# A change to a kernel

A Trainium2 kernel in raw Bass. Each change is traced through the code before it is run; then its result is given, and at the end why.

## The inputs

From the reference program:

~~~python
D_MODEL = 1024
BATCH = 1
SEQ = 256
DEPTH = 2
A_HEADS = 16
A_KV_HEADS = 4
A_HEAD_DIM = 64
A_REP = A_HEADS // A_KV_HEADS
IDX_HEADS = 8
IDX_DIM = 64
IDX_TOPK_MAX = 256
Q_BLOCK = 128
A_Q = A_HEADS * A_HEAD_DIM
A_KV = A_KV_HEADS * A_HEAD_DIM
A_IN = A_Q + 2 * A_KV + IDX_HEADS * IDX_DIM + IDX_DIM + IDX_HEADS
A_SPLITS = (A_Q, A_Q + A_KV, A_Q + 2 * A_KV, A_Q + 2 * A_KV + IDX_HEADS * IDX_DIM,
            A_Q + 2 * A_KV + IDX_HEADS * IDX_DIM + IDX_DIM)
B_HEADS = 4
B_DK = D_MODEL // 2 // B_HEADS
B_DV = D_MODEL // B_HEADS
B_GATE_RANK = 16
B_GATE_TAU = 16.0
B_CHUNK = 64
B_QK = B_HEADS * B_DK
B_V = B_HEADS * B_DV
B_IN = 2 * B_QK + 2 * B_V + B_GATE_RANK
B_SPLITS = (B_QK, 2 * B_QK, 2 * B_QK + B_V, 2 * B_QK + 2 * B_V)
D_FF = 4 * D_MODEL
ROPE_THETA = 500000.0
ROT_DIM = A_HEAD_DIM // 4
LN_EPS = 1e-5
RMS_EPS = 1e-6
DN_ALPHA = (2 * DEPTH) ** 0.25
DN_BETA = (8 * DEPTH) ** -0.25
N_A_LAYERS = (DEPTH + 1) // 2
N_B_LAYERS = DEPTH // 2
DEPTH_2 = 1
def setup_inputs(seed=0):
    out = dict(first_inputs(seed))
    for name, value in second_inputs(seed + 1).items():
        if name != "x":
            out[name + "_2"] = value
    return out
def setup_inputs(seed=0):
    import zlib
    import numpy as np
    out = dict(_drawn_inputs(seed))
    spreads = {}
    factors = {'b_b_a': 4.426,
     'b_g_norm': 8.0,
     'b_fgt_2': 32.856,
     'lam_q1_2': 4.431,
     'lam_k1_2': 3.186,
     'lam_k2_2': 2.822,
     'diff_norm_2': 2.768,
     'b_glu_2': 7.302,
     'conv_dw_b_2': 3.971,
     'conv_ln_g_2': 2.797,
     'conv_ln_b_2': 8.0,
     'b_gate_2': 8.0,
     'ffn_dw_b_2': 3.892}
    for name, (base, spread) in spreads.items():
        noise = np.random.default_rng([zlib.crc32(name.encode()), seed]).standard_normal(out[name].shape)
        drawn = base * np.exp(spread * noise) if base else spread * noise
        out[name] = __import__('jax').numpy.asarray(drawn.astype(out[name].dtype))
    for name, factor in factors.items():
        out[name] = (out[name] * factor).astype(out[name].dtype)
    return out
~~~

## The kernel

This version passes the check below. Parts that the changes do not touch are left out, as marked.

~~~python
import numpy as np
import concourse.bass as bass
from concourse import mybir
from concourse.alu_op_type import AluOpType as ALU
from contextlib import ExitStack
P = 128
S = 256
D = 1024
DB = D // P
RING = 4
UT = 16
UW = UT * P
AHEAD = 3
# ... lines 14 to 17 left out
ALPHA = 4 ** 0.25
# ... lines 19 to 40 left out
U0 = {}
NU = 0
for _name, _n in UNITS:
    U0[_name] = NU
    NU += _n
GLA_FILL = {1: ("gr", 0), 3: ("gr", 1)}
def plan():
    job, last, n = {}, {}, [0]
    def add(name, i=0, unit=None, banks=1):
        job[name, i] = n[0]
        n[0] += banks
        if unit:
            last[U0[unit] + i] = n[0] - 1
    def units(name, count, banks=1):
        for i in range(count):
            add(name, i, name, banks)
    def norm(name, mean=False):
# ... lines 58 to 63 stand in the diff
        add("idx", i)
    add("rope", 3); units("v", 1); add("idx", 4); add("idx", 5)
    add("q", 0, "q"); add("q", 1, "q"); add("rope", 4); add("q", 2, "q"); add("rope", 5)
    add("scores", 0, banks=2); add("q", 3, "q")
    for p in range(1, 8):
# ... lines 69 to 78 stand in the diff
            units("gv", 4)
            for l in range(7):
                if l in GLA_FILL:
                    add(*GLA_FILL[l], GLA_FILL[l][0])
                add("level", l)
            add("gr", 2, "gr"); add("kd", 0); add("kd", 1); add("state", 0); add("state", 1)
            for i in range(4):
# ... lines 86 to 92 stand in the diff
        units(name, COUNT[name])
    add("gate0", 0, "gate0"); add("gate0", 1, "gate0"); add("ya_sq"); add("gate0", 2, "gate0"); add("ya_rstd", 0); add("ya_rstd", 1)
    add("gate0", 3, "gate0"); units("br0", 2, 2); units("gate3", 4); units("br3", 2, 2)
    add("gate1", 0, "gate1"); add("gate1", 1, "gate1"); add("conv_mean"); add("gate1", 2, "gate1"); add("conv_sq")
    add("gate1", 3, "gate1"); add("conv_rstd"); units("br1", 2, 2); units("gate2", 4); units("br2", 2, 2)
# ... lines 98 to 100 left out
    units("fu", FB)
    for i in range(DB):
        add("fd", i)
    for u in range(COUNT["fd"]):
        last[U0["fd"] + u] = job["fd", (UT * u + UT - 1) // FB]
    norm("post_ffn")
# ... lines 107 to 113 stand in the diff
NC = sum(n for _, n in CONSTS)
def shape_constants():
    c = np.zeros((P, NC), np.float32)
    def put(name, a):
        c[:, CC[name]:CC[name] + a.shape[1]] = a
    i = np.arange(P)
# ... lines 120 to 131 left out
    for l in range(6):
        half = 32 >> l
# ... lines 134 to 136 left out
    put("scan", np.broadcast_to((np.arange(S) % 64 != 0).astype(np.float32), (P, S)))
    rot = (i % 64 < 16).astype(np.float32)
    inv = np.float32(500000.0) ** (-np.arange(0, 16, 2, dtype=np.float32) / np.float32(16))
    put("inv", (rot * inv[i % 8])[:, None])
    put("rot", rot[:, None])
    put("norot", 1.0 - rot[:, None])
# ... lines 143 to 148 stand in the diff
    i32 = mybir.dt.int32
    ACT, AX = mybir.ActivationFunctionType, mybir.AxisListType
    ctx = ExitStack()
    with ctx:
        def sem(name):
            return ctx.enter_context(nc.semaphore(name))
        def sbuf(name, shape, dt=f32, where=ctx):
            return where.enter_context(nc.sbuf_tensor(name, shape, dt))
# ... lines 157 to 161 left out
        xh = sbuf("xh", [P, DB, S], f32r)
        xl = sbuf("xl", [P, DB, S], f32r)
# ... lines 164 to 166 left out
        zsum = sbuf("zsum", [P, S])
        dev = sbuf("dev", [P, 8])
        inv = sbuf("inv", [P, 8])
        def const(name, a=0, b=None):
            n = dict(CONSTS)[name]
            return consts[:, CC[name] + a:CC[name] + (n if b is None else b)]
        def vcol(name, i=0):
            return vec[:, COL[name] + i:COL[name] + i + 1]
        ident, ones = const("ident"), const("ones", 0, P)
        lg = [sbuf(f"lg{i}", [P, 2, S]) for i in range(2)]
        pr = [sbuf(f"pr{i}", [P, 2, S]) for i in range(2)]
        pT = [sbuf(f"pT{i}", [P, 4, P]) for i in range(2)]
        nmax = sbuf("nmax", [P, 2, 2])
# ... lines 180 to 185 stand in the diff
        (narrow_a, qT, kT, kswap, v_tok, iqT, ikT, cosT, sinT, ang, turns, posi, iw, iwT, work, selbias, rbuf0, rbuf1, rtmp,
         top8, pT2, pT3, sc4, sc5, amax, asum, ainv) = stage(
            ("narrow_a", [P, DB, 136]), ("qT", [P, 8, S]), ("kT", [P, 2, S]), ("kswap", [P, 2, S]),
# ... lines 189 to 221 left out
        lin = [ctx.enter_context(nc.psum_tensor(f"lin{i}", [P, 2, S], f32)) for i in range(RING)]
        att = [ctx.enter_context(nc.psum_tensor(f"att{i}", [P, 512], f32)) for i in range(4)]
        raw_full = [sem(f"raw_full{i}") for i in range(RING)]
        hi_ready = sem("hi_ready")
        lo_ready, pool_lo_ready = sem("lo_ready"), sem("pool_lo_ready")
        job_done = sem("job_done")
        evac = [sem(f"evac{i}") for i in range(RING)]
        x_loaded, consts_loaded, vec_loaded = sem("x_loaded"), sem("consts_loaded"), sem("vec_loaded")
        cols_loaded, iw_rows = sem("cols_loaded"), sem("iw_rows")
        pos_loaded, narrow_a_loaded, gla_loaded = sem("pos_loaded"), sem("narrow_a_loaded"), sem("gla_loaded")
        mix_loaded, mem_loaded, out_stored = sem("mix_loaded"), sem("mem_loaded"), sem("out_stored")
        split_hi, split_lo = sem("split_hi"), sem("split_lo")
        reduced, trig = sem("reduced"), sem("trig")
        roped, kswapped = sem("roped"), sem("kswapped")
        idx_acc = sem("idx_acc")
        lg_ready, neg_ready, exp_done, p_ready = sem("lg_ready"), sem("neg_ready"), sem("exp_done"), sem("p_ready")
        pT_psum, pT_sb, pv_psum, o_done = sem("pT_psum"), sem("pT_sb"), sem("pv_psum"), sem("o_done")
        a_exp, a_inv, a_scaled = sem("a_exp"), sem("a_inv"), sem("a_scaled")
# ... lines 240 to 245 stand in the diff
        gr_tanh, lvl_arg, lvl_exp, lvl_qk, attn_acc = sem("gr_tanh"), sem("lvl_arg"), sem("lvl_exp"), sem("lvl_qk"), sem("attn_acc")
        state_psum, state_ready = sem("state_psum"), sem("state_ready")
        kd_ready, q_decayed, gla_squared, gla_y = sem("kd_ready"), sem("q_decayed"), sem("gla_squared"), sem("gla_y")
        fg_soft, fc_ready = sem("fg_soft"), sem("fc_ready")
        lam_dot, lam_exp = sem("lam_dot"), sem("lam_exp")
        ya_squared, b_y, b_hi, b_lo = sem("ya_squared"), sem("b_y"), sem("b_hi"), sem("b_lo")
        mixed, conv_done, conv_normed, conv_tanh = sem("mixed"), sem("conv_done"), sem("conv_normed"), sem("conv_tanh")
        ff_tap, ff_conv, ff_tanh, ff_y, ff_hi, ff_lo = sem("ff_tap"), sem("ff_conv"), sem("ff_tanh"), sem("ff_y"), sem("ff_hi"), sem("ff_lo")
        dve_step, act_step = sem("dve_step"), sem("act_step")
        def counts(events):
            n, out = 0, {}
            for name, k in events:
                out[name] = n
                n += k
            return out
# ... lines 261 to 275 stand in the diff
            if u in POOL_LOWS:
                eng.wait_ge(pool_lo_ready, u - POOL_LOWS[0] + 1)
            else:
                eng.wait_ge(lo_ready, per(u + 1 - (len(POOL_LOWS) if u > POOL_LOWS[0] else 0), g, RING))
        def evacuated(eng, j, g=None):
            eng.wait_ge(evac[j % RING], per(j // RING + 1, g, 1))
        def filled(eng, j, g=None):
            eng.wait_ge(job_done, per(j + 1, g, RING))
        class Chain:
            def __init__(self, eng, s):
                self.eng, self.sem, self.n, self.g, self.step = eng, s, 0, None, 0
            def link(self, ins):
                ins.then_inc(self.sem, 1)
                self.n += 1
                self.eng.wait_ge(self.sem, per(self.n, self.g, self.step))
# ... lines 291 to 295 left out
        UNITS_ATT = [("D", j, t) for j in range(4) for t in range(2)] \
# ... lines 297 to 312 left out
        def att_scores(u, m):
            bank, at = (m, 0) if UNITS_ATT[u][0] == "D" else (u % 2, S * m)
# ... lines 315 to 341 left out
        def _(pool):
            def low_part(u):
                pool.wait_ge(hi_ready, u + 1)
                nc.gpsimd.tensor_tensor(wlo[u % RING][:], raw[u % RING][:], whi[u % RING][:].bitcast(f32), ALU.subtract).then_inc(pool_lo_ready, 1)
# ... lines 346 to 357 left out
        def _(pe):
            mm = nc.tensor.matmul
            def bank(j, g=None):
                if j >= RING:
                    evacuated(pe, j - RING, g)
                return lin[j % RING]
            def three(out, w, a, first, last):
                mm(out, w[0], a[0], start=first, stop=False)
                mm(out, w[0], a[1], start=False, stop=False)
                return mm(out, w[1], a[0], start=False, stop=last)
            def tile(u, i, n=1):
                return (whi[u % RING][:, i * P:(i + n) * P], wlo[u % RING][:, i * P:(i + n) * P])
            def arrived(u, g=None):
                low_ready(pe, u, g)
# ... lines 372 to 378 left out
            def unit_first(u, j, event, g=None):
                arrived(u, g)
                o = bank(j, g)
                def with_high(c):
                    pe.wait_ge(split_hi, SPLIT[event] + c + 1)
                    for m in range(2):
                        for k in (2 * c, 2 * c + 1):
                            w = tile(u, m * DB + k)
                            mm(o[:, m, :], w[0], xh[:, k, :], start=m == k == 0, stop=False)
                            mm(o[:, m, :], w[1], xh[:, k, :], start=False, stop=False)
                def with_low(c):
                    have(event, c + 1)
                    for m in range(2):
                        for k in (2 * c, 2 * c + 1):
                            last = mm(o[:, m, :], tile(u, m * DB + k)[0], xl[:, k, :], start=False, stop=m == 1 and k == DB - 1)
                    return last
                with_high(0)
                for c in range(1, 4):
# ... lines 397 to 406 stand in the diff
                last.then_inc(job_done, 1)
            def unit_tok(u, j):
                arrived(u)
                o = bank(j)
# ... lines 411 to 414 left out
                last.then_inc(job_done, 1)
# ... lines 416 to 423 left out
            def ups(name, event=None):
                for i in range(COUNT[name]):
                    if event and i == 0:
                        unit_first(U0[name], JOB[name, 0], event)
                    else:
                        unit_up(U0[name] + i, JOB[name, i])
            def have(event, n=4):
                pe.wait_ge(split_lo, SPLIT[event] + n)
            def keep_warm(n):
                for _ in range(n):
                    mm(att[0][:, 0:P], ident, ident, start=True, stop=True)
            def token_sum(o, col, block, first, last, width=P):
                flat = o[:].rearrange("p a s -> p (a s)")
                for t in range(2):
                    ins = mm(flat[:, (col + t) * width:(col + t + 1) * width], block[:, t * P:(t + 1) * P], ones[:, 0:width],
                             start=first and t == 0, stop=last and t == 1)
                return ins
            def square_sum(name, blocks=DB):
# ... lines 442 to 450 left out
                last.then_inc(job_done, 1)
            def spread(name, i=0, heads=1):
                pe.wait_ge(inv_ready, INV[name] + 1)
                o = bank(JOB[name + "_rstd", i])
                for n in range(heads):
                    for t in range(2):
                        col = 2 * (i * heads + n) + t
                        last = mm(o[:, n, t * P:(t + 1) * P], inv[:, col:col + 1].broadcast_to([P, P]), ident, start=True, stop=True)
                last.then_inc(job_done, 1)
            def norm(name, idle=6):
                keep_warm(idle)
                square_sum(name)
                keep_warm(2)
                spread(name)
                keep_warm(11)
            def layer_norm(name):
# ... lines 467 to 473 stand in the diff
                    pe.wait_ge(neg_ready, free_after(u, "FX"))
                for m in range(2):
                    o = att_scores(u, m)
                    w = att_keys(u, m)
                    q = slice((m if t is None else t) * P, (m if t is None else t) * P + P)
# ... lines 479 to 593 left out
            for s in range(8 + 3):
# ... lines 595 to 601 left out
                if 3 <= s:
                    pair_values(s - 3)
# ... lines 604 to 610 stand in the diff
                    up, dn = f"up{layer}{half}", f"dn{layer}{half}"
                    with pe.Fori(0, 2) as g:
                        for i in range(RING):
                            if half == i == 0:
# ... lines 615 to 623 stand in the diff
            ups("gk")
            pe.wait_ge(gla_loaded, 32)
            pe.wait_ge(normed, NORMED["ln1"] + 4)
            o = bank(JOB["alow", 0])
            for k in range(DB):
                last = mm(o[0:16, 0, :], narrow_b[:, k, :], h[:, k, :], start=k == 0, stop=k == DB - 1)
            last.then_inc(job_done, 1)
            evacuated(pe, JOB["alow", 0])
            for i in range(2):
# ... lines 633 to 636 left out
                last.then_inc(job_done, 1)
# ... lines 638 to 678 left out
            for t in range(2):
                for i in range(2):
# ... lines 681 to 693 left out
                    last.then_inc(job_done, 1)
            unit_up(U0["gr"] + 3, JOB["gr", 3])
            o = bank(JOB["gla_sq", 0])
            for hd in range(4):
                pe.wait_ge(gla_squared, hd + 1)
                for b in range(2):
                    last = token_sum(o, 2 * hd, z[:, 2 * hd + b, :], hd == b == 0, hd == 3 and b == 1, 64)
            last.then_inc(job_done, 1)
            keep_warm(3)
# ... lines 703 to 709 stand in the diff
            ups("aq", "mix")
            pe.wait_ge(mix_loaded, 48)
            o = bank(JOB["fg", 0])
            for k in range(DB):
                last = mm(o[0:8, 0, :], narrow_f[:, k, :], z[:, k, :], start=k == 0, stop=k == DB - 1)
            last.then_inc(job_done, 1)
# ... lines 716 to 835 left out
        def _(act):
            f = nc.scalar.activation
            chain = Chain(act, act_step)
            eps_ln, eps_rms, one = const("ln_eps"), const("rms_eps"), const("one")
            def two(t, c):
                return t[:, 2 * c:2 * c + 2, :]
            def high_part(u, g=None, used=None):
                if u >= NU:
                    return
                act.wait_ge(raw_full[u % RING], per(16 * (u // RING + 1), g, 16))
                if u >= RING:
                    act.wait_ge(job_done, per(LAST[u - RING] + 1 if used is None else used, g, RING))
                f(whi[u % RING][:], raw[u % RING][:], ACT.Copy).then_inc(hi_ready, 1)
# ... lines 849 to 851 left out
            def passed(name):
                for i in range(COUNT[name]):
                    high_part(U0[name] + i + AHEAD)
# ... lines 855 to 862 left out
            def squares(name, src, ready, n=4, bias=None):
                for c in range(n):
                    ready(c)
                    if bias is None:
                        last = f(squares_of[c][:], two(src, c), ACT.Square)
                    else:
                        for m in range(2):
                            last = f(squares_of[c][:, m, :], src[:, 2 * c + m, :], ACT.Square, bias=bias(2 * c + m))
                    last.then_inc(squared, 1)
            def deviation(name, over, eps, n=2):
# ... lines 873 to 877 left out
                sums = lin[j % RING][:].rearrange("p a s -> p (a s)")[:, 0:n * width].rearrange("p (n w) -> p n w", w=width)[:, :, 0]
                f(dev[:, 0:n], sums, ACT.Sqrt, scale=1.0 / over, bias=eps).then_inc(evac[j % RING], 1)
            def is_scaled(name):
                return lambda c: act.wait_ge(scaled, SCALED[name] + c + 1) if c < 3 else evacuated(act, JOB[name + "_rstd", 0])
            def is_normed(name):
# ... lines 883 to 890 stand in the diff
                        is_scaled(name)(c)
                        for m in (2 * c, 2 * c + 1):
                            last = f(xh[:, m, :], z[:, m, :], ACT.Identity, bias=bias(m))
# ... lines 894 to 972 left out
            for s in range(8 + 3):
# ... lines 974 to 977 left out
                if 2 <= s < 10:
                    pair_transposed(s - 2)
# ... lines 980 to 986 stand in the diff
                    up, dn = f"up{layer}{half}", f"dn{layer}{half}"
                    base = 8 * (2 * layer + half)
                    with act.Fori(0, 2) as g:
                        for i in range(RING):
                            j = JOB[up, i]
                            high_part(U0[up] + i + AHEAD, g, j)
                            filled(act, j, g)
# ... lines 994 to 1002 stand in the diff
            act.dma_start(w_a2[:], w_a2_d).then_inc(gla_loaded, 16)
            for i in range(2):
# ... lines 1005 to 1009 left out
            f(alow[:], lin[j % RING][0:16, 0, :], ACT.Copy).then_inc(evac[j % RING], 1)
# ... lines 1011 to 1014 left out
            f(decay[:], decay[:], ACT.Ln, bias=one).then_inc(softplus, 1)
            def gla_fill(name, i):
                unit(name, i)
                f(two(rgate, i), lin[JOB[name, i] % RING][:], ACT.Tanh, scale=0.5).then_inc(gr_tanh, 1)
# ... lines 1019 to 1036 left out
            for t in range(2):
                j = JOB["kd", t]
                filled(act, j)
                f(kd_tok[:, t, :], lin[j % RING][:].rearrange("p a s -> p (a s)"), ACT.Copy).then_inc(evac[j % RING], 1)
            for t in range(2):
                for i in range(2):
                    j = JOB["gla_o", 2 * t + i]
                    filled(act, j)
                    f(qk[:, 4 * i:4 * i + 4, t * P:(t + 1) * P], lin[j % RING][:].rearrange("p a (b s) -> p (a b) s", s=P), ACT.Copy).then_inc(evac[j % RING], 1)
            for hd in range(4):
                if hd % 2 == 0:
                    evacuated(act, JOB["gla_o", 2 + hd // 2])
                if hd == 2:
                    evacuated(act, JOB["gla_o", 3])
                f(two(z, hd), two(qk, hd), ACT.Square).then_inc(gla_squared, 1)
# ... lines 1052 to 1058 stand in the diff
            deviation("pre_mix", D, eps_rms)
            act.dma_start(narrow_f[:], narrow_f_d).then_inc(mix_loaded, 16)
            act.dma_start(lamv[:], lam_d.partition_broadcast(P)).then_inc(mix_loaded, 16)
            act.dma_start(bfg[:], b_fgt_d).then_inc(mix_loaded, 16)
            split("mix", z, is_scaled("pre_mix"))
# ... lines 1064 to 1068 left out
            f(fc[:], fc[:], ACT.Ln, bias=one[0:8, :]).then_inc(fg_soft, 1)
# ... lines 1070 to 1219 left out
        def _(dve):
# ... lines 1221 to 1223 left out
            def two(t, c):
                return t[:, 2 * c:2 * c + 2, :]
            def over(row, n=2):
                return row[:, None, :].broadcast_to([P, n, S])
            def psum(j, g=None):
                filled(dve, j, g)
                return lin[j % RING]
            def read_out(ins, j):
                ins.then_inc(evac[j % RING], 1)
            def low_part(u, g=None):
                if u < NU:
                    dve.wait_ge(hi_ready, per(u + 1, g, RING))
                    v.tensor_tensor(wlo[u % RING][:], raw[u % RING][:], whi[u % RING][:].bitcast(f32), ALU.subtract).then_inc(lo_ready, 1)
# ... lines 1237 to 1242 left out
            def inverse(name, n=2):
                for c in PAIRS.get(name, ()):
                    dve.wait_ge(squared, SQUARED[name] + c + 1)
                    sq = squares_of[c]
# ... lines 1247 to 1249 left out
            def center(name, t, width, n=4):
                j = JOB[name + "_mean", 0]
                p = psum(j)
                for c in range(n):
                    ins = v.scalar_tensor_tensor(out=two(t, c), in0=over(p[:, 0, :]), scalar=-1.0 / width, in1=two(t, c), op0=ALU.mult, op1=ALU.add)
                    if c < n - 1:
                        ins.then_inc(centered, 1)
                    else:
                        read_out(ins, j)
            def is_centered(name, n=4):
                dve.wait_ge(centered, CENTERED[name] + n - 1)
                evacuated(dve, JOB[name + "_mean", 0])
            def scale(name, c, src, dst, g_name, i=0):
                j = JOB[name + "_rstd", 0]
                p = psum(j)
                for m in (2 * c, 2 * c + 1):
                    ins = v.scalar_tensor_tensor(out=dst[:, m, :], in0=src[:, m, :], scalar=vcol(g_name, i + m), in1=p[:, 0, :], op0=ALU.mult, op1=ALU.mult)
# ... lines 1267 to 1270 left out
            def layer_norm(name, layer, event, g_name, b_name):
                def bias(m):
                    return vcol(b_name, DB * layer + m)
                def low_biased(c):
                    dve.wait_ge(split_hi, SPLIT[event] + c + 1)
# ... lines 1276 to 1285 stand in the diff
                        low_biased(c - 1)
                if event:
# ... lines 1288 to 1302 left out
            def rms_residual(name, g_name):
# ... lines 1304 to 1306 left out
                for c in range(4):
                    for m in (2 * c, 2 * c + 1):
                        ins = v.scalar_tensor_tensor(out=z[:, m, :], in0=z[:, m, :], scalar=vcol(g_name, m), in1=p[:, 0, :], op0=ALU.mult, op1=ALU.mult)
                        if m == DB - 1:
                            read_out(ins, j)
                            evacuated(dve, j)
                        elif m % 2:
# ... lines 1314 to 1330 stand in the diff
                if u >= 2:
                    dve.wait_ge(exp_done, u - 1)
# ... lines 1333 to 1367 left out
            link(v.tensor_scalar(ang[:], ang[:], const("inv"), None, ALU.mult))
# ... lines 1369 to 1383 left out
            link(v.tensor_scalar(cosT[:], cosT[:], const("rot"), const("norot"), ALU.mult, ALU.add))
# ... lines 1385 to 1397 left out
            for i in range(6):
# ... lines 1399 to 1401 left out
                for n, hd in enumerate(heads):
                    first = i in (0, 2) and n == 0
                    ins = v.scalar_tensor_tensor(out=work[:, t, 0:w], in0=rbuf[i % 2][:, n * w:(n + 1) * w], scalar=iw[:, t, hd:hd + 1],
# ... lines 1405 to 1421 left out
            def pair_neg(p):
                j = JOB["scores", p]
                for e in range(2):
# ... lines 1425 to 1428 left out
                    for m in range(2):
                        w = P * (m + 1)
                        last = v.tensor_tensor_reduce(out=scores[n][:, m, 0:w], in0=lin[(j + e) % RING][:, m, 0:w], in1=selbias[:, m, 0:w],
                                                      scale=-64 ** -0.5, scalar=3.0e38, op0=ALU.add, op1=ALU.min, accum_out=amax[:, n, m:m + 1])
# ... lines 1433 to 1465 left out
            def mlp(layer):
                for half in range(2):
                    up, dn = f"up{layer}{half}", f"dn{layer}{half}"
                    base = 8 * (2 * layer + half)
                    with dve.Fori(0, 2) as g:
                        for i in range(RING):
                            low_part(U0[up] + i + AHEAD, g)
                            evacuated(dve, JOB[up, i], g)
                            v.tensor_tensor(sqr[i % 2][:], relu[i % 2][:], relu[i % 2][:], ALU.mult).then_inc(sqr_done, 1)
# ... lines 1475 to 1494 stand in the diff
            next_low("gk")
            for i in range(2):
                j = JOB["gate_a", i]
                p = psum(j)
# ... lines 1499 to 1512 left out
            def level_args(l):
                half = 32 >> l
# ... lines 1515 to 1520 left out
            def level_pairs(l):
                half = 32 >> l
# ... lines 1523 to 1525 left out
                for side, src in ((0, gkT), (1, gqT)):
                    part = [t.rearrange("p a (n two w) -> p (a n) two w", two=2, w=half)[:, :, side, :] for t in (qk[:, 4 * (l % 2):4 * (l % 2) + 4, :], src[:], decay[:])]
                    ins = v.tensor_tensor(part[0], part[1], part[2], ALU.mult)
# ... lines 1529 to 1583 left out
            for c in (1, 2):
                for i in range(2):
# ... lines 1586 to 1588 left out
                    for n in range(2):
                        hd = 2 * i + n
                        ins = v.scalar_tensor_tensor(out=state[c][:, hd, :], in0=state[c - 1][:, hd, :], scalar=decay[:, hd, c * 64 + 63:c * 64 + 64],
                                                     in1=att[2 * c - 2 + i][:, n * S:(n + 1) * S], op0=ALU.mult, op1=ALU.add)
                    ins.then_inc(state_ready, 1)
            def gated(hd):
                evacuated(dve, JOB["gla_o", hd // 2])
                evacuated(dve, JOB["gla_o", 2 + hd // 2])
                for dv in range(2):
                    m = 2 * hd + dv
                    ins = v.scalar_tensor_tensor(out=rgate[:, m, :], in0=rgate[:, m, :], scalar=vcol("b_g_norm", dv), in1=qk[:, m, :], op0=ALU.mult, op1=ALU.mult)
# ... lines 1600 to 1608 left out
            for hd in range(4):
                j = JOB["gla_rstd", hd // 2]
                p = psum(j)
                if hd % 2:
                    ins = v.scalar_tensor_tensor(out=two(qk, hd), in0=two(rgate, hd), scalar=0.5, in1=over(p[:, 1, :]), op0=ALU.mult, op1=ALU.mult)
                    read_out(ins, j)
                else:
                    ins = v.scalar_tensor_tensor(out=two(qk, hd), in0=two(rgate, hd), scalar=0.5, in1=over(p[:, 0, :]), op0=ALU.mult, op1=ALU.mult)
# ... lines 1617 to 1636 left out
            link(v.tensor_tensor_scan(out=fc[:], data0=const("ones")[0:8, :], data1=fgt[:], initial=0.0, op0=ALU.mult, op1=ALU.add))
# ... lines 1638 to 1643 left out
            def conv_taps(n0, n1):
                for n in range(n0, min(n1, 4 * CONV_K)):
# ... lines 1646 to 1649 left out
                    else:
                        ins = v.scalar_tensor_tensor(out=conv[:, b, :], in0=x, scalar=w, in1=conv[:, b, :], op0=ALU.mult, op1=ALU.add)
# ... lines 1652 to 1669 left out
            def branch_sum(n, b, i, event=None):
                for c in (2 * i, 2 * i + 1):
# ... lines 1672 to 1677 left out
                    else:
                        ins = v.scalar_tensor_tensor(out=two(z, c), in0=t[:], scalar=0.5, in1=two(z, c), op0=ALU.mult, op1=ALU.add)
# ... lines 1680 to 1684 left out
            for s in range(10):
                next_low(*(("c", s) if s < 4 else ("s", s - 4)))
                if s < 4 and s % 2:
# ... lines 1688 to 1691 left out
                    for m in range(2):
                        b = s - 1 + m
                        ins = v.scalar_tensor_tensor(out=upad[:, b, CPAD:], in0=p[:, m, :], scalar=vcol("b_glu_2", b), in1=mtmp[0][:, m, :], op0=ALU.add, op1=ALU.mult)
# ... lines 1695 to 1710 left out
            for i in range(1, 4):
# ... lines 1712 to 1715 left out
                elif i == 3:
                    for c in range(2):
                        j = JOB["ya_rstd", c]
                        p = psum(j)
                        for n in range(2):
                            hd = 2 * c + n
                            ins = v.scalar_tensor_tensor(out=aqT[:, hd, :], in0=aqT[:, hd, :], scalar=hvec[:, 40:41], in1=p[:, n, :], op0=ALU.mult, op1=ALU.mult)
# ... lines 1723 to 1751 left out
            for b in range(4):
                ins = v.scalar_tensor_tensor(out=conv[:, b, :], in0=conv[:, b, :], scalar=vcol("conv_ln_g_2", b), in1=p[:, 0, :], op0=ALU.mult, op1=ALU.mult)
# ... lines 1754 to 1805 left out
            for s in range(FB + 2):
                if s < FB:
# ... lines 1808 to 1810 left out
                    for m in range(2):
                        x, acc, b = fpad[u % 2][:, m, :], fconv[:, u % 2, m, :], FB * m + u
                        link(v.scalar_tensor_tensor(out=acc, in0=x[:, 1:1 + S], scalar=vcol("ffn_dw_2", 2 * FB + b), in1=acc, op0=ALU.mult, op1=ALU.add))
                        ins = v.scalar_tensor_tensor(out=acc, in0=x[:, 2:2 + S], scalar=vcol("ffn_dw_2", 4 * FB + b), in1=acc, op0=ALU.mult, op1=ALU.add)
# ... lines 1815 to 1852 left out
def weight_units(i):
    a, b, w2, br = i["a_w_in"][0], i["b_w_in"][0], i["w_in_2"][0], i["w_branch_2"][0]
    wg, up, dn = i["w_gate_2"][0], i["w_up_2"][0], i["w_down_2"][0]
# ... lines 1856 to 1865 left out
    for layer in range(2):
        for half in range(2):
# ... lines 1868 to 1879 left out
    return np.stack([unit for name, _ in UNITS for unit in g[name]])
# ... lines 1881 to 1909 left out
~~~

## The check

Each version is built for the chip and then run in the instruction-level simulator with its race detector on. The run must end, and the outputs must be finite and agree with the reference within bounds. A version can fail by a data race, a semaphore race, a deadlock, NaN or inf, wrong values, a read of memory that it has not written, or a refusal by the build. The simulator fills memory that was never written with NaN and refuses most reads of bytes that still belong to an earlier tile. The race detector takes semaphore waits and drains, with what follows from them, as order. Queue order serves between TensorE's matmuls and transposes, except in the row-tile case below; on another engine it does not order a compute instruction's write after an earlier compute instruction's read, whatever the distance. It also counts as data races, when nothing orders them, two engines on one PSUM bank and 32-partition quadrant, reads included; two matmuls from different row tiles of one tiling mode into one bank and quadrant; and two Pool instructions in which different Q7 cores both read or both write the same 16 partitions, the cores being counted from each operand's start partition. A wait on an engine's compute instruction covers its earlier compute instructions. Most reads of SBUF or PSUM bytes last written under another tensor's name are refused, padding included.

## Change 1, to the kernel above

~~~diff
--- before.py
+++ after.py
@@ -58,6 +58,9 @@
         if mean:
             add(name + "_mean")
         add(name + "_sq"); add(name + "_rstd")
+    def narrow_units(name, ln):
+        add(name, 0, name); add(name, 1, name); add(ln + "_shift"); add(name, 2, name); add(name, 3, name, 2)
+        norm(ln, True)
     add("ik"); units("iq", 2); add("iw"); add("rope", 0); add("rope", 1); add("rope", 2)
     units("k", 1)
     for i in range(4):
@@ -69,10 +72,16 @@
         if p in (2, 4):
             add("rope", 5 + p // 2)
         add("scores", p, banks=2)
-    units("ao", 4); norm("ln0", True)
+    narrow_units("ao", "ln0")
     for layer in range(2):
         for half in range(2):
-            units(f"up{layer}{half}", 8); units(f"dn{layer}{half}", 8)
+            units(f"up{layer}{half}", 8)
+            if half == 0:
+                units(f"dn{layer}0", 8)
+        for i in range(8):
+            if i == 4:
+                add(f"ln{2 * layer + 1}_shift")
+            add(f"dn{layer}1", i, f"dn{layer}1")
         norm(f"ln{2 * layer + 1}", True)
         if layer == 0:
             units("gq", 2); units("gk", 2); add("alow"); add("gate_a", 0); add("gate_a", 1)
@@ -86,7 +95,7 @@
                 add("gla_o", i)
             add("gr", 3, "gr")
             add("gla_sq"); add("gla_rstd", 0); add("gla_rstd", 1)
-            units("go", 4); norm("ln2", True)
+            narrow_units("go", "ln2")
     norm("pre_mix")
     units("aq", 2); add("fg")
     for name in ("ak", "av", "fq", "fk", "fv", "c", "s"):
@@ -107,7 +116,7 @@
     return job, last
 JOB, LAST = plan()
 CONSTS = [("ident", P), ("ones", S), ("causal", S), ("chunk", S), ("perm", P), ("level", 7 * 64), ("scan", S),
-          ("inv", 1), ("rot", 1), ("norot", 1), ("ln_eps", 1), ("rms_eps", 1), ("one", 1), ("zero", 1)]
+          ("inv", 1), ("rot", 1), ("norot", 1), ("ln_eps", 1), ("rms_eps", 1), ("one", 1), ("zero", 1), ("neg", 8)]
 CC = {}
 for _name, _n in CONSTS:
     CC[_name] = sum(n for m, n in CONSTS[:len(CC)])
@@ -143,6 +152,7 @@
     put("ln_eps", np.full((P, 1), 1e-5))
     put("rms_eps", np.full((P, 1), 1e-6))
     put("one", np.ones((P, 1)))
+    put("neg", -np.ones((P, 8)))
     return c
 def build(nc, units_d, x_d, mem_d, pos_d, vec_d, const_d, narrow_a_d, narrow_b_d, narrow_f_d, w_a2_d, b_fgt_d, lam_d, out_d):
     f32, f32r = mybir.dt.float32, mybir.dt.float32r
@@ -180,6 +190,7 @@
         rsum = sbuf("rsum", [P, 2, 2])
         rinv = sbuf("rinv", [P, 2])
         squares_of = pr + lg
+        shsq = pT[0][0:1, 0:2, :].rearrange("p a s -> p (a s)")
         def stage(*tensors):
             with ExitStack() as own:
                 return [sbuf(t[0], t[1], t[2] if len(t) > 2 else f32, own) for t in tensors]
@@ -240,6 +251,7 @@
         a_pT_psum, a_pT_sb = sem("a_pT_psum"), [sem("a_pT_even"), sem("a_pT_odd")]
         a_pv_psum, a_done = sem("a_pv_psum"), sem("a_done")
         z_summed, centered, squared, normed = sem("z_summed"), sem("centered"), sem("squared"), sem("normed")
+        shifted, near_squared, near_added, shift_squared = sem("shifted"), sem("near_squared"), sem("near_added"), sem("shift_squared")
         paired, scaled, inv_ready = sem("paired"), sem("scaled"), sem("inv_ready")
         sqr_done, fhi, flo = sem("sqr_done"), sem("fhi"), sem("flo")
         softplus = sem("softplus")
@@ -261,15 +273,18 @@
         SPLIT = counts([(e, 4) for e in ("x", "ao", "mlp0", "gla", "go", "mlp1", "mix", "out", "mem", "xq")] + [("xo", 2), ("ffn", 4)])
         NORMED = counts([("ln0", 4), ("ln1", 4), ("ln2", 4), ("ln3", 4), ("post_mix", 4), ("post_x", 4), ("post_ffn", 4)])
         SCALED = counts([(e, 3) for e in ("ln0", "ln1", "ln2", "ln3", "pre_mix", "mem", "pre_x", "pre_ffn")])
-        CENTERED = counts([(e, 3) for e in ("ln0", "ln1", "ln2", "ln3", "conv")])
-        SQUARED = counts([("ln0", 4), ("ln1", 4), ("ln2", 4), ("ln3", 4), ("pre_mix", 4), ("conv", 2), ("mem", 4),
+        CENTERED = counts([("conv", 1)])
+        LN = {"ln0": 0, "ln1": 1, "ln2": 2, "ln3": 3}
+        SQUARED = counts([("pre_mix", 4), ("conv", 2), ("mem", 4),
                           ("post_mix", 4), ("pre_x", 4), ("post_x", 4), ("pre_ffn", 4), ("post_ffn", 4)])
-        PAIRS = {"ln0": (2, 3), "ln1": (2, 3), "ln2": (2, 3), "ln3": (2, 3), "conv": (0, 1), "mem": range(4), "post_mix": range(4),
+        PAIRS = {"conv": (0, 1), "mem": range(4), "post_mix": range(4),
                  "post_x": range(4), "post_ffn": range(4)}
         PAIRED = counts([(e, len(p)) for e, p in PAIRS.items()])
         INV = counts([(e, 1) for e in ("ln0", "ln1", "gla", "ln2", "ln3", "pre_mix", "ya", "conv", "mem", "post_mix", "pre_x",
                                        "post_x", "pre_ffn", "post_ffn")])
-        SUMMED = {"ln0": 0, "ln1": 8, "ln2": 16, "ln3": 24}
+        SUMMED = {ln: 8 * i for ln, i in LN.items()}
+        NEAR = counts([("ln0", 5), ("ln1", 6), ("ln2", 5), ("ln3", 6)])
+        ADDED = {ln: 5 * i for ln, i in LN.items()}
         def per(n, g, step):
             return n if g is None else n + g * step
         def low_ready(eng, u, g=None):
@@ -397,10 +412,31 @@
                     with_high(c)
                     with_low(c - 1)
                 with_low(3).then_inc(job_done, 1)
-            def unit_down(u, j, first, g=None):
+            def near_sum(ln):
+                pe.wait_ge(z_summed, SUMMED[ln] + 4)
+                mm(bank(JOB[ln + "_shift", 0])[:, 0, :], ones, zsum[:], start=True, stop=True).then_inc(job_done, 1)
+            def unit_narrow(u, j, ln=None, two_jobs=False):
+                arrived(u)
+                for m in range(2):
+                    if m == 0 or two_jobs:
+                        o = bank(j + m)
+                    for k in range(DB):
+                        last = three(o[:, 0 if two_jobs else m, :], tile(u, m * DB + k), (xh[:, k, :], xl[:, k, :]), k == 0, k == DB - 1)
+                    if m or two_jobs:
+                        last.then_inc(job_done, 1)
+                    elif ln:
+                        near_sum(ln)
+            def narrow_units(name, ln, event):
+                unit_first(U0[name], JOB[name, 0], event)
+                unit_narrow(U0[name] + 1, JOB[name, 1])
+                unit_narrow(U0[name] + 2, JOB[name, 2], ln)
+                unit_narrow(U0[name] + 3, JOB[name, 3], two_jobs=True)
+            def unit_down(u, j, first, g=None, ln=None):
                 arrived(u, g)
                 o = bank(j, g)
                 for k in range(UT):
+                    if ln and k == UT // 2:
+                        near_sum(ln)
                     if first is not None and k % 2 == 0:
                         pe.wait_ge(flo, first + k // 2 + 1)
                     last = three(o[:, 0, :], tile(u, k), (fh[:, k, :], fl[:, k, :]), k == 0, k == UT - 1)
@@ -467,7 +503,18 @@
                 keep_warm(5)
                 pe.wait_ge(z_summed, SUMMED[name] + DB)
                 mm(bank(JOB[name + "_mean", 0])[:, 0, :], ones, zsum[:], start=True, stop=True).then_inc(job_done, 1)
-                norm(name)
+                pe.wait_ge(near_added, ADDED[name] + 5)
+                o = bank(JOB[name + "_sq", 0])
+                token_sum(o, 0, squares_of[0][:, 0, :], True, False)
+                keep_warm(1)
+                pe.wait_ge(shift_squared, LN[name] + 1)
+                flat = o[:].rearrange("p a s -> p (a s)")
+                for t in range(2):
+                    last = mm(flat[:, t * P:t * P + 8], shsq[:, t * P:(t + 1) * P], const("neg")[0:1, :], start=False, stop=t == 1)
+                last.then_inc(job_done, 1)
+                keep_warm(2)
+                spread(name)
+                keep_warm(8)
             def att_logits(u):
                 k, i, t = UNITS_ATT[u]
                 if free_after(u, "FX"):
@@ -604,7 +651,7 @@
                 if 2 <= s < 10:
                     pair_transposes(s - 2)
             keep_warm(9)
-            ups("ao", "ao")
+            narrow_units("ao", "ln0", "ao")
             layer_norm("ln0")
             def mlp(layer):
                 for half in range(2):
@@ -615,9 +662,13 @@
                                 unit_first(U0[up], JOB[up, 0], f"mlp{layer}", g)
                             else:
                                 unit_up(U0[up] + i, JOB[up, i], g)
-                    with pe.Fori(0, 2) as g:
-                        for i in range(RING):
-                            unit_down(U0[dn] + i, JOB[dn, i], None if i else 8 * (2 * layer + half), g)
+                    if half == 0:
+                        with pe.Fori(0, 2) as g:
+                            for i in range(RING):
+                                unit_down(U0[dn] + i, JOB[dn, i], None if i else 16 * layer, g)
+                    else:
+                        for i in range(8):
+                            unit_down(U0[dn] + i, JOB[dn, i], None if i else 16 * layer + 8, ln=f"ln{2 * layer + 1}" if i == 4 else None)
                 layer_norm(f"ln{2 * layer + 1}")
             mlp(0)
             ups("gq", "gla")
@@ -703,7 +754,7 @@
             for i in range(2):
                 spread("gla", i, 2)
             keep_warm(9)
-            ups("go", "go")
+            narrow_units("go", "ln2", "go")
             layer_norm("ln2")
             mlp(1)
             norm("pre_mix")
@@ -883,8 +934,16 @@
                 return lambda c: act.wait_ge(normed, NORMED[name] + c + 1)
             def is_centered(name, n=4):
                 return lambda c: act.wait_ge(centered, CENTERED[name] + c + 1) if c < n - 1 else evacuated(act, JOB[name + "_mean", 0])
+            def near_squares(name, ready, blocks):
+                ready()
+                c, m = blocks[0] // 2, blocks[0] % 2
+                f(squares_of[c][:, m:m + len(blocks), :], z[:, blocks[0]:blocks[0] + len(blocks), :], ACT.Square).then_inc(near_squared, 1)
+            def is_shifted(name, c):
+                return lambda: act.wait_ge(shifted, 4 * LN[name] + 3 + c)
             def layer_norm(name, event, bias):
-                squares(name, z, is_centered(name))
+                j = JOB[name + "_mean", 0]
+                filled(act, j)
+                f(shsq, lin[j % RING][0:1, 0, :], ACT.Square, scale=D ** -0.5).then_inc(shift_squared, 1)
                 deviation(name, D, eps_ln)
                 if event:
                     for c in range(4):
@@ -980,7 +1039,16 @@
                 if s >= 3:
                     pair_result(s - 3)
             split("ao", qT, lambda c: act.wait_ge(a_done, 2 * c + 2))
-            passed("ao")
+            def narrow_units(name, ln):
+                for i in range(4):
+                    high_part(U0[name] + i + AHEAD)
+                    if i == 3:
+                        near_squares(ln, is_shifted(ln, 0), (0, 1))
+                        near_squares(ln, is_shifted(ln, 1), (2, 3))
+                        near_squares(ln, lambda: evacuated(act, JOB[name, 2]), (4, 5))
+                near_squares(ln, lambda: evacuated(act, JOB[name, 3]), (6,))
+                near_squares(ln, lambda: evacuated(act, JOB[name, 3] + 1), (7,))
+            narrow_units("ao", "ln0")
             layer_norm("ln0", "mlp0", lambda m: vcol("ln_mix_b", m))
             def mlp(layer):
                 for half in range(2):
@@ -994,9 +1062,20 @@
                             f(relu[i % 2][:], lin[j % RING][:], ACT.Relu).then_inc(evac[j % RING], 1)
                             act.wait_ge(sqr_done, per(base + i + 1, g, RING))
                             f(fh[:, bass.ds(g * 8 + 2 * i, 2), :], sqr[i % 2][:], ACT.Copy).then_inc(fhi, 1)
-                    with act.Fori(0, 2) as g:
-                        for i in range(RING):
-                            high_part(U0[dn] + i + AHEAD, g, JOB[dn, i])
+                    if half == 0:
+                        with act.Fori(0, 2) as g:
+                            for i in range(RING):
+                                high_part(U0[dn] + i + AHEAD, g, JOB[dn, i])
+                    else:
+                        ln = f"ln{2 * layer + 1}"
+                        for i in range(8):
+                            high_part(U0[dn] + i + AHEAD)
+                            if i == 5:
+                                near_squares(ln, is_shifted(ln, 0), (0, 1))
+                                near_squares(ln, is_shifted(ln, 1), (2, 3))
+                            if i >= 5:
+                                near_squares(ln, lambda: evacuated(act, JOB[dn, i - 1]), (i - 1,))
+                        near_squares(ln, lambda: evacuated(act, JOB[dn, 7]), (7,))
                 layer_norm(f"ln{2 * layer + 1}", "gla" if layer == 0 else None, lambda m: vcol("ln_mlp_b", m))
             mlp(0)
             act.dma_start(narrow_b[:], narrow_b_d).then_inc(gla_loaded, 16)
@@ -1052,7 +1131,7 @@
             gla_fill("gr", 3)
             deviation("gla", S, eps_rms, 8)
             split("go", qk, lambda c: evacuated(act, JOB["gla_rstd", c // 2]) if c % 2 else act.wait_ge(gla_y, c // 2 + 1))
-            passed("go")
+            narrow_units("go", "ln2")
             layer_norm("ln2", "mlp1", lambda m: vcol("ln_mix_b", DB + m))
             mlp(1)
             squares("pre_mix", z, is_scaled("ln3"), 4, lambda m: vcol("ln_mlp_b", DB + m))
@@ -1276,10 +1355,17 @@
                     for m in (2 * c, 2 * c + 1):
                         ins = v.scalar_tensor_tensor(out=xl[:, m, :], in0=z[:, m, :], scalar=bias(m), in1=xh[:, m, :].bitcast(f32), op0=ALU.add, op1=ALU.subtract)
                     ins.then_inc(split_lo, 1)
-                center(name, z, D)
+                j = JOB[name + "_mean", 0]
+                p = psum(j)
+                for c in range(4):
+                    ins = v.scalar_tensor_tensor(out=two(z, c), in0=over(p[:, 0, :]), scalar=-1.0 / D, in1=two(z, c), op0=ALU.mult, op1=ALU.add)
+                    if c == 3:
+                        read_out(ins, j)
+                    elif c == 2:
+                        link(ins)
                 inverse(name)
                 link(v.memset(zsum[:], 0.0))
-                is_centered(name)
+                evacuated(dve, j)
                 for c in range(4):
                     scale(name, c, z, z, g_name, DB * layer)
                     if event and c:
@@ -1314,17 +1400,45 @@
                             link(ins)
                     v.tensor_tensor(two(h, c), two(h, c), two(z, c), ALU.add).then_inc(normed, 1)
                 dve.wait_ge(normed, NORMED[name] + 4)
-            def add_up(m, n, g=None):
-                v.tensor_tensor(zsum[:, None, :], zsum[:, None, :], z[:, m, :] if g is not None else z[:, m:m + 1, :], ALU.add).then_inc(z_summed, 1)
-                dve.wait_ge(z_summed, per(n, g, RING))
-            def residual(name, norm):
+            def add_up(m, n):
+                v.tensor_tensor(zsum[:, None, :], zsum[:, None, :], z[:, m:m + 1, :], ALU.add).then_inc(z_summed, 1)
+                dve.wait_ge(z_summed, n)
+            def near_shift(ln, src, alpha):
+                j = JOB[ln + "_shift", 0]
+                p = psum(j)
+                for n, c in enumerate((2, 3, 0, 1)):
+                    v.scalar_tensor_tensor(out=two(z, c), in0=over(p[:, 0, :]), scalar=-2.0 / D / (alpha if c >= 2 else 1.0),
+                                           in1=two(src if c >= 2 else z, c), op0=ALU.mult, op1=ALU.add).then_inc(shifted, 1)
+                read_out(v.scalar_tensor_tensor(out=zsum[:], in0=p[:, 0, :], scalar=-8.0 / D, in1=zsum[:], op0=ALU.mult, op1=ALU.add), j)
+                evacuated(dve, j)
+                dve.wait_ge(shifted, 4 * LN[ln] + 4)
+            def add_squares(ln, n, squares, a, b):
+                dve.wait_ge(near_squared, NEAR[ln] + squares)
+                v.tensor_tensor(a, a, b, ALU.add).then_inc(near_added, 1)
+                dve.wait_ge(near_added, ADDED[ln] + n)
+            def residual(name, ln):
+                sq = squares_of
                 for i in range(4):
                     low_part(U0[name] + i + AHEAD)
                     j = JOB[name, i]
-                    read_out(v.scalar_tensor_tensor(out=two(z, i), in0=two(h, i), scalar=ALPHA, in1=psum(j)[:], op0=ALU.mult, op1=ALU.add), j)
-                    evacuated(dve, j)
-                    for m in (2 * i, 2 * i + 1):
-                        add_up(m, SUMMED[norm] + m + 1)
+                    if i == 2:
+                        near_shift(ln, h, ALPHA)
+                    elif i == 3:
+                        add_squares(ln, 1, 2, sq[0][:], sq[1][:])
+                        add_squares(ln, 2, 3, sq[0][:], sq[2][:])
+                        add_squares(ln, 3, 3, sq[0][:, 0, :], sq[0][:, 1, :])
+                    if i < 3:
+                        read_out(v.scalar_tensor_tensor(out=two(z, i), in0=two(z if i == 2 else h, i), scalar=ALPHA, in1=psum(j)[:], op0=ALU.mult, op1=ALU.add), j)
+                        evacuated(dve, j)
+                        for m in (2 * i, 2 * i + 1):
+                            add_up(m, SUMMED[ln] + m + 1)
+                    else:
+                        for m in (6, 7):
+                            j = JOB[name, 3] + m - 6
+                            read_out(v.scalar_tensor_tensor(out=z[:, m, :], in0=z[:, m, :], scalar=ALPHA, in1=psum(j)[:, 0, :], op0=ALU.mult, op1=ALU.add), j)
+                            evacuated(dve, j)
+                            add_up(m, SUMMED[ln] + m + 1)
+                            add_squares(ln, 4 + m - 6, 4 + m - 6, sq[0][:, 0, :], sq[3][:, m - 6, :])
             def att_neg(u):
                 k, i, t = UNITS_ATT[u]
                 dve.wait_ge(lg_ready, u + 1)
@@ -1475,20 +1589,31 @@
                             dve.wait_ge(fhi, per(base + i + 1, g, RING))
                             at = bass.ds(g * 8 + 2 * i, 2)
                             v.tensor_tensor(fl[:, at, :], sqr[i % 2][:], fh[:, at, :].bitcast(f32), ALU.subtract).then_inc(flo, 1)
-                    with dve.Fori(0, 2) as g:
-                        for i in range(RING):
-                            low_part(U0[dn] + i + AHEAD, g)
+                    if half == 0:
+                        with dve.Fori(0, 2) as g:
+                            for i in range(RING):
+                                low_part(U0[dn] + i + AHEAD, g)
+                                j = JOB[dn, i]
+                                p = psum(j, g)
+                                m = bass.ds(g * 4 + i, 1)
+                                read_out(v.scalar_tensor_tensor(out=z[:, m, :], in0=h[:, m, :], scalar=ALPHA, in1=p[:, 0:1, :], op0=ALU.mult, op1=ALU.add), j)
+                    else:
+                        ln, sq = f"ln{2 * layer + 1}", squares_of
+                        for i in range(8):
+                            low_part(U0[dn] + i + AHEAD)
                             j = JOB[dn, i]
-                            p = psum(j, g)
-                            m = bass.ds(g * 4 + i, 1)
-                            if half == 0:
-                                ins = v.scalar_tensor_tensor(out=z[:, m, :], in0=h[:, m, :], scalar=ALPHA, in1=p[:, 0:1, :], op0=ALU.mult, op1=ALU.add)
-                            else:
-                                ins = v.tensor_tensor(z[:, m, :], z[:, m, :], p[:, 0:1, :], ALU.add)
-                            read_out(ins, j)
-                            if half:
-                                evacuated(dve, j, g)
-                                add_up(m, SUMMED[f"ln{2 * layer + 1}"] + i + 1, g)
+                            if i == 4:
+                                near_shift(ln, z, 1.0)
+                            elif i == 6:
+                                add_squares(ln, 1, 2, sq[0][:], sq[1][:])
+                            elif i == 7:
+                                add_squares(ln, 2, 4, sq[0][:], sq[2][:])
+                                add_squares(ln, 3, 5, sq[0][:, 0, :], sq[0][:, 1, :])
+                                add_squares(ln, 4, 5, sq[0][:, 0, :], sq[3][:, 0, :])
+                            read_out(v.tensor_tensor(z[:, i, :], z[:, i, :], psum(j)[:, 0, :], ALU.add), j)
+                            evacuated(dve, j)
+                            add_up(i, SUMMED[ln] + i + 1)
+                        add_squares(ln, 5, 6, sq[0][:, 0, :], sq[3][:, 1, :])
                 layer_norm(f"ln{2 * layer + 1}", layer, "gla" if layer == 0 else None, "ln_mlp_g", "ln_mlp_b")
             mlp(0)
             next_low("gq")
~~~

### Trace

1. Hunks in order.
- plan: `narrow_units` adds job `ln_shift` between units 1 and 2, and unit 3 takes 2 banks. `dn{layer}1` gets `_shift` before i=4.
- CONSTS: `neg`, 8 columns of -1.
- `shsq`: a [1, 256] view of `pT[0]`, partition 0.
- New semaphores `shifted`, `near_squared`, `near_added`, `shift_squared`. CENTERED, SQUARED and PAIRS lose ln0..ln3. LN, NEAR and ADDED are new.
- PE: `near_sum`, `unit_narrow`, `unit_down(ln=)`; `layer_norm` gets a token sum plus a K=1 matmul; the half 1 down loop is unrolled.
- ACT: `near_squares` into `squares_of`; `layer_norm` reads the mean bank into `shsq`.
- DVE: `layer_norm` centres inline; `near_shift`, `add_squares`, a new `residual`, an unrolled down loop.

2. Jobs and slots, with a = JOB["ao",0]. Units 0 and 1 are a and a+1, shift a+2, unit 2 a+3, unit 3 a+4 and a+5, mean a+6, sq a+7, rstd a+8. The slot is j % 4.
`unit_narrow(U0+2, a+3, ln)` takes `bank(a+3)`, runs m=0, calls `near_sum` (increments `job_done` for a+2), then m=1 increments for a+3. The increments come in plan order. `bank(a+3)` needs a-1 evacuated and `bank(a+2)` needs a-2; both precede this phase.
With `two_jobs`, `bank(a+4)` needs a evacuated and `bank(a+5)` needs a+1, both read out by `residual` at i=0,1. `LAST` for unit 3 is a+5, its last user.
In the down loop with d = JOB[dn,0]: d..d+3, shift d+4, unit 4 at d+5. `bank(d+5)` needs d+1, `bank(d+4)` needs d. `near_sum` waits `z_summed` ≥ SUMMED+4, reached after DVE i=3, which needs only job d+3. No cycle forms here.

3. Counts. `shifted`: 4 per norm, order c = 2, 3, 0, 1. `is_shifted(ln,0)` waits 4·LN+3 (c=0 done) and `is_shifted(ln,1)` waits 4·LN+4, which match.
`near_squared` in `narrow_units`: (0,1), (2,3), (4,5), (6), (7) give 5. In the MLP: i=5 gives 2 plus block 4, i=6 block 5, i=7 block 6, the tail block 7, total 6. NEAR has 5, 6, 5, 6.
`residual` waits 2, 3, 3, 4, 5, each the square it adds. The MLP waits 2, then 4 for `sq[2]` (blocks 4 and 5), 5, 5 for block 6, 6 for block 7. `near_added` gets 5 per norm and PE waits `ADDED+5`. CENTERED now starts conv at 0, with n-1 = 1 increment for n=2. The counts agree.

4. Is there a deadlock through `high_part`? ACT at i=3 runs `high_part(U0+6)`, which waits `job_done` ≥ LAST[U0+2]+1 = a+4, so job a+3. PE finishes a+3 after `near_sum`, which needs DVE i=1 only. DVE at i=2 first waits `low_part(U0+5)`, on ACT i=2, which needs a+1. DVE at i=3 waits `low_part(U0+6)`, then squares 2 and 3; ACT has `shifted` and `evacuated(a+3)` from DVE i=2. Every wait points backwards.

5. SBUF order around `near_shift`. ACT reads `z` blocks 0-3 after `shifted`. The next writes to those blocks are the centring in `layer_norm`, after `add_squares` has waited all of `near_squared`. DVE ends `near_shift` with `dve.wait_ge(shifted, 4 * LN[ln] + 4)` before reading blocks 4-7. `zsum` is written by DVE only after `psum(j)`, so after PE's read. Each `add_squares` waits its own `near_added`. PE's read of `sq[0]` in `token_sum` precedes the next norm's writes through `job_done`. These close.

6. Values. Let T be the sum over blocks 0-3 (512 features); the shift is s = 2T/D. Blocks 0-3 lose s directly. In `residual`, blocks 4-7 hold h − s/α, and the later `ALPHA` multiply gives αh − s + psum. `zsum` holds 4 blocks per partition and must lose 4s = 8T/D, as written. The variance sum is Σz² − M²/D. `shsq` = (M·D^-0.5)² = M²/D, times -1, accumulated into columns t·128..t·128+8. `deviation` reads column 0 of each width. `token_sum` starts the group at t=0, clearing the bank's bits, overwrites at t=1, and the K=1 matmuls then add on set bits. The arithmetic holds.

7. The K=1 matmuls into the sq bank. Operands are `shsq` and `const("neg")[0:1, :]`, both SBUF at partition 0, f32, a single row tile. They follow a `shift_squared` wait. They run in a different tiling than the K=128 `token_sum`, and the rule names only row tiles of one mode. `shsq` is written under the name `pT0` by ACT before PE reads it. Earlier users of `pT[0]` stand in lines left out.

8. The mean bank, j = JOB[name+"_mean",0] (a+6 for ln0), `lin[j % 4]`. PE writes `[:, 0, :]` and increments `job_done`. `lin` is [P, 2, 256] f32, 2048 bytes per partition, one bank.
ACT: `filled(act, j)`, then `f(shsq, lin[j % RING][0:1, 0, :], ACT.Square, ...).then_inc(shift_squared, 1)`, reading partition 0, quadrant 0.
DVE: `p = psum(j)`, which is `filled(dve, j)`, then four `scalar_tensor_tensor` with `in0=over(p[:, 0, :])` on all 128 partitions, quadrant 0 included.
Does anything order the two reads? Both wait only `job_done` ≥ j+1.
DVE after ACT: `shift_squared` is waited by PE alone. DVE's last wait on ACT is `near_squared` for block 7, an instruction that precedes the `shsq` one, so it does not cover it.
ACT after DVE: ACT has no `evacuated(act, j)` before its read, and its last DVE wait is `evacuated(JOB[name,3]+1)`, earlier than the centring. The removed `squares(name, z, is_centered(name))` read SBUF only; ACT did not read this bank before.
An indirect path through PE does not exist: PE waits `shift_squared` before finishing the sq job, but DVE reaches that job only in `inverse`, after the four centring reads.
The Trainium skill, "PSUM — Partial Sum Buffer", states that two engines on one bank and quadrant collide, a ScalarE read against a VectorE read included. The check counts that pair as a data race. Nothing orders these two reads.

9. Reuse of that bank by PE at job j+4 waits only DVE's `read_out`. PE has also waited `shift_squared` before then, so ACT's read precedes the overwrite.

10. Remaining places. `inverse(name)` finds no PAIRS entry for ln0..ln3 and skips the pairing loop. The body of `spread` waits `inv_ready` as before. The width that `deviation` uses is in lines left out. Four semaphores and 32 bytes of constants are small growth. Leaving the `Fori` for half 1 keeps absolute counts: `flo` waits 16·layer+8, equal to the old 8·(2·layer+1).

11. Weighing. Counts, deadlock paths and arithmetic close in steps 2-6. Step 8 leaves an ACT read and DVE reads of the mean bank, quadrant 0, unordered on every schedule, first at ln0, before any output is compared. A build refusal of the K=1 matmul is possible but no printed line shows it. The forecast is a data race on the PSUM bank of `ln0_mean`.

Verdict before the run: it fails with a data race (chance of passing: 5 in 100).

### Result

The version failed with a data race.

~~~text
PsumBankConflict: PSUM bank conflict (core 0): Activation READ(lin2) and the earlier DVE READ(lin2) both use PSUM bank 2, partitions 0-31, and nothing orders them: the earlier instruction is DVE instruction #230 and engine Activation is only synchronized with DVE instructions through #226.
Prior Instruction I-11519 : DVE TensorScalarPtr out=[dt.float32@z_set+1024:[[2048, 128], [1, 512]]] in=[dt.float32@lin2_set:[[512, 128], [0, 2], [1, 256]], -0.0009765625, dt.float32@z_set+1024:[[2048, 128], [1, 512]]] op0=AluOpType.mult reverse0=False op1=AluOpType.add reverse1=False apply_transpose=False is_tensor_scalar_addr=False is_scalar_tensor_tensor=True is_tensor_tensor_scan=False negate_second_output=False  update:S[dve_step]++1
Current Instruction I-9427 : ACT Activation wait:S[job_done]>=47 out=[dt.float32@pT0_set:[[512, 1], [1, 256]]] in=[dt.float32@lin2_set:[[512, 1], [1, 256]], 0, 0.03125, 0] func=ActivationFunctionType.Square  update:S[shift_squared]++1
~~~

## Trying a fix

Step 8 of the trace found this fault. The current instruction is its ACT `Square` into `shsq`; the prior is its DVE centring read for c = 2, the one that updates `dve_step`. The job is 46 (`job_done` >= 47), hence `lin2`. A wait on `shift_squared` in DVE orders the pair.

~~~diff
--- before.py
+++ after.py
@@ -1358,4 +1358,5 @@
                 j = JOB[name + "_mean", 0]
                 p = psum(j)
+                dve.wait_ge(shift_squared, LN[name] + 1)
                 for c in range(4):
                     ins = v.scalar_tensor_tensor(out=two(z, c), in0=over(p[:, 0, :]), scalar=-1.0 / D, in1=two(z, c), op0=ALU.mult, op1=ALU.add)
~~~

All four centring reads now follow the ACT read in every norm, since `shift_squared` gains one per norm and `LN[name]` runs 0 to 3. ACT needs only the mean job and the DVE evacuations before it, so no cycle forms. The wait adds no semaphore or space. What remains is a second fault that the first hid: the K=1 matmuls, the earlier users of `pT[0]` in left-out lines, or the later norms. That risk is moderate. Chance of passing: 85 in 100.

The patched version passed the check.

The run confirms that one DVE wait removes the conflict and that no second fault stood behind it in the simulator; the patched version was not run on a chip. The patch cures the fault. It gives up only the overlap of ACT's read with DVE's centring. `evacuated(act, j)` in place of `filled(act, j)` before the `shsq` read would also order them: PE waits `shift_squared` before it reuses that bank. That placing was not run.

## Why change 1 failed

The deciding rule comes from the Trainium skill, "PSUM — Partial Sum Buffer": two engines on one bank and quadrant collide, read against read included. Before the change, DVE made the same reads through `center`, while ACT squared `z` in SBUF behind `is_centered` and left this bank to DVE. By that page, reads that overlap on a chip raise `PSUM_COLLISION`: status 1004 and mostly wrong data for the readers (not run on a chip).

The trace in hindsight. Step 8 decided the case and holds: it named both reads, the wait on `job_done` that they share, and the absent order in each direction.

Steps that leaned on left-out lines include step 3 (n=2 for conv), step 7 (earlier users of `pT[0]`), and steps 6 and 10 (the width in `deviation`). The patched version differs from the failing one by one wait and passes, so the simulator found no fault at these places, nor in the counts, the deadlock paths and the arithmetic. The build refusal of the K=1 matmul, left possible in step 11, did not occur.

To carry over. When a change gives a second engine an access, even a read, to a PSUM bank and quadrant that another engine already accesses, check that a semaphore wait, or a chain of waits through another engine, orders the two; both waiting on the matmul's completion does not order them with each other.
